# A change to a kernel

A Trainium2 kernel in raw Bass. Each change is traced through the code before it is run; then its result is given, and at the end why.

## The inputs

From the reference program:

~~~python
D_MODEL = 1024
BATCH = 1
SEQ = 1024
DEPTH = 1
GRID_W = 64
CTX_LEN = 256
HEAD_DIM = 64
N_Q_HEADS = 12
N_KV_HEADS = 4
Q_PER_KV = N_Q_HEADS // N_KV_HEADS
ATTN_WIDTH = N_Q_HEADS * HEAD_DIM
KV_WIDTH = N_KV_HEADS * HEAD_DIM
N_FOURIER_GROUPS = 4
FOURIER_GROUP_DIM = 64
FOURIER_WIDTH = N_FOURIER_GROUPS * FOURIER_GROUP_DIM
MIX_WIDTH = FOURIER_WIDTH + ATTN_WIDTH
IN_WIDTH = FOURIER_WIDTH + ATTN_WIDTH + 2 * KV_WIDTH
Q_BLOCK = 128
ROPE_BASE = 10000.0
N_EXPERTS = 16
EC_CAPACITY_FACTOR = 2
D_EXPERT = 2048
N_MOD = 6
NORM_EPS = 1e-6
kernel_name = "hymba_fnet_gqa_ec_moe_dit"
_drawn_inputs = setup_inputs
def setup_inputs(seed: int = 0) -> dict:
    key = jax.random.key(seed)
    ks = jax.random.split(key, 20)
    f32 = jnp.float32
    nrm = lambda k, shp, s: jax.random.normal(k, shp, f32) * s
    return {
        "x": nrm(ks[0], (BATCH, SEQ, D_MODEL), 1.0),
        "c": nrm(ks[1], (BATCH, D_MODEL), 1.0),
        "ctx": nrm(ks[2], (BATCH, CTX_LEN, D_MODEL), 1.0),
        "c_ctx": nrm(ks[3], (D_MODEL,), 1.0),
        "w_mod": nrm(ks[4], (DEPTH, D_MODEL, N_MOD * D_MODEL), 0.5 * D_MODEL ** -0.5),
        "b_mod": nrm(ks[5], (DEPTH, N_MOD * D_MODEL), 0.02),
        "norm_mix_g": 1.0 + nrm(ks[6], (DEPTH, D_MODEL), 0.1),
        "norm_ffn_g": 1.0 + nrm(ks[7], (DEPTH, D_MODEL), 0.1),
        "w_in": nrm(ks[8], (DEPTH, D_MODEL, IN_WIDTH), D_MODEL ** -0.5),
        "w_four": nrm(ks[9], (DEPTH, N_FOURIER_GROUPS, FOURIER_GROUP_DIM, FOURIER_GROUP_DIM), FOURIER_GROUP_DIM ** -0.5),
        "q_norm_g": 1.0 + nrm(ks[10], (DEPTH, HEAD_DIM), 0.1),
        "k_norm_g": 1.0 + nrm(ks[11], (DEPTH, HEAD_DIM), 0.1),
        "w_out": nrm(ks[12], (DEPTH, MIX_WIDTH, D_MODEL), MIX_WIDTH ** -0.5),
        "w_router": nrm(ks[13], (DEPTH, D_MODEL, N_EXPERTS), D_MODEL ** -0.5),
        "w_gate": nrm(ks[14], (DEPTH, N_EXPERTS, D_MODEL, D_EXPERT), D_MODEL ** -0.5),
        "w_up": nrm(ks[15], (DEPTH, N_EXPERTS, D_MODEL, D_EXPERT), D_MODEL ** -0.5),
        "w_down": nrm(ks[16], (DEPTH, N_EXPERTS, D_EXPERT, D_MODEL), D_EXPERT ** -0.5),
        "final_norm_g": 1.0 + nrm(ks[17], (D_MODEL,), 0.1),
    }
def setup_inputs(seed=0):
    import zlib
    import numpy as np
    out = dict(_drawn_inputs(seed))
    spreads = {}
    factors = {'ctx': 8.0,
     'c_ctx': 3.504,
     'b_mod': 4.156,
     'norm_mix_g': 4.409,
     'norm_ffn_g': 3.05,
     'q_norm_g': 8.0,
     'k_norm_g': 8.0}
    for name, (base, spread) in spreads.items():
        noise = np.random.default_rng([zlib.crc32(name.encode()), seed]).standard_normal(out[name].shape)
        drawn = base * np.exp(spread * noise) if base else spread * noise
        out[name] = __import__('jax').numpy.asarray(drawn.astype(out[name].dtype))
    for name, factor in factors.items():
        out[name] = (out[name] * factor).astype(out[name].dtype)
    return out
~~~

## The kernel

This version passes the check below. Parts that the changes do not touch are left out, as marked.

~~~python
from contextlib import ExitStack
import numpy as np
import concourse.bass as bass
from concourse import mybir
P = 128
D = 1024
N = 1024
L = 256
HD = 64
NQ, NKV = 12, 4
REP = NQ // NKV
FG, FD = 4, 64
FW = FG * FD
QW, KW = NQ * HD, NKV * HD
IN = FW + QW + 2 * KW
QK = QW + KW
# ... lines 17 to 23 left out
KD = D // P
TL, TC = N // P, L // P
TS = TL + TC
KEYS = N + L
HALF = N // 2 + 1
UC = 512
UM = 256
# ... lines 31 to 39 left out
def constants():
    n, m = np.arange(N)[:, None], np.arange(HALF)[None, :]
    turn = 2 * np.pi * ((n * m) % N) / N
# ... lines 43 to 45 left out
    two = np.eye(P // FD)
# ... lines 47 to 54 left out
    rope = np.stack([cos, sin]).astype(np.float32)
    return {"dft": dft, "chan": chan, "rope": rope}
def build(nc, a, out):
    ctx = ExitStack()
    def dram(name, shape, dt):
        return nc.dram_tensor(name, shape, dt, kind="Internal").ap()
    def sem(name):
        return ctx.enter_context(nc.semaphore(name))
    def sb(name, shape, dt=F32, where=ctx):
        return where.enter_context(nc.sbuf_tensor(name, shape, dt))
    x_d = a["x"].rearrange("b (t p) d -> (b t) p d", p=P)
    ctx_d = a["ctx"].rearrange("b (t p) d -> (b t) p d", p=P)
    out_d = out.rearrange("b (t p) d -> (b t) p d", p=P)
    w_mod = a["w_mod"][0].rearrange("(k p) n -> p k n", p=P)
    w_in = a["w_in"][0].rearrange("(k p) n -> p k n", p=P)
# ... lines 70 to 72 left out
    def row(v):
        return v.partition_broadcast(P)
    q_d = dram("q_scratch", [TL, P, NQ * 2 * P], F32)
    h2_d = dram("h2_scratch", [N, D], F32)
    acc_d = dram("acc_scratch", [N, D], F32)
    with ctx:
        psum = ctx.enter_context(nc.psum_tensor("banks", [P, 8, 512], F32))
        ident = sb("ident", [P, P])
        ones = sb("ones", [P, P])
        rows = sb("rows", [P, 4, D])
        G1, SH2, SC2, G2 = range(4)
        aff = sb("aff", [E, N])
        eps_c = sb("eps_c", [P, 2])
        K = ExitStack()
        ks = sb("ks", [P, NKV, KEYS], F32R, K)
        vs = sb("vs", [P, TS, NKV, 2, HD], F32R, K)
        f_tok = sb("f_tok", [P, TL, FW], F32, K)
        y_t = sb("y_t", [P, 2, N], F32, K)
        A = ExitStack()
        unit = [sb(f"unit{i}", [P, KD, UM], F32, A) for i in range(2)]
        win = sb("win", [P, KD, IN], F32, A)
        vec = sb("vec", [5 * KD, P], F32, A)
        c_sig = sb("c_sig", [P, KD, 2], F32, A)
        bg_col = sb("bg_col", [P, 3 * KD], F32, A)
        bm_col, g_col = bg_col[:, 0:2 * KD], bg_col[:, 2 * KD:3 * KD]
        mod_col = sb("mod_col", [P, 2, 2, KD], F32, A)
        xt = sb("xt", [P, D], F32, A)
        xn = sb("xn", [P, D], F32, A)
        junk = sb("junk", [P, D], mybir.dt.bfloat16, A)
        ht = [sb(f"ht{i}", [P, KD, P], F32, A) for i in range(2)]
        stat = sb("stat", [P, 4], F32, A)
        prj = sb("prj", [P, IN], F32, A)
        g_qk = sb("g_qk", [P, 2, HD], F32, A)
        rope = sb("rope", [P, 2, TL, HD], F32, A)
        sq = sb("sq", [P, QK], F32, A)
# ... lines 108 to 150 stand in the diff
            def _(sp):
                for r, v in ((0, a["c"].rearrange("b (k p) -> (b k) p", p=P)), (KD, a["c_ctx"].rearrange("(k p) -> k p", p=P)),
# ... lines 153 to 191 stand in the diff
                pool.memset(ones[:, :], 1.0)
                pool.memset(eps_c[:, 0:1], -0.5)
                pool.memset(eps_c[:, 1:2], EPS * D)
                pool.wait_ge(s["pool_order"], 1)
                pool.affine_select(out=ident[:, :], in_=ident[:, :], compare_op=ALU.not_equal, fill=1.0,
                                   base=0, pattern=[[-1, P]], channel_multiplier=1).then_inc(s["ident_done"], 1)
# ... lines 198 to 210 stand in the diff
                    after(pool, s["hl_done"], n)
                    pool.tensor_tensor(sq[:, c0:QK], prj[:, FW + c0:FW + QK], prj[:, FW + c0:FW + QK], ALU.mult).then_inc(s["pool_qk"], 1)
                    pool.tensor_copy(vs[:, n, :, 0, :], prj[:, FW + QK:IN].rearrange("p (h d) -> p h d", d=HD)).then_inc(s["pool_v"], 1)
                    if kind == "lat":
                        pool.tensor_copy(f_tok[:, n - TC, :], prj[:, 0:FW]).then_inc(s["f_done"], 1)
                    pool.wait_ge(s["ss16_done"], n + 1)
                    after(pool, s["hl_done"], n)
# ... lines 218 to 233 stand in the diff
                        act.wait_ge(s["cols_done"], 2)
                    j = 1 if kind == "ctx" else 0
                    for k in range(KD // 2):
                        i = act.activation(ht[par][:, k, :], psum[:, XT, k * P:(k + 1) * P], ACT.Identity,
                                           scale=mod_col[:, 0, j, k:k + 1], bias=mod_col[:, 1, j, k:k + 1])
                    i.then_inc(s["hTa"], 1)
                def two(n, par, kind):
                    act.wait_ge(s["proj_done"], n + 1)
                    c0 = 0 if kind == "lat" else FW + QW
                    after(act, s["pool_v"], n)
                    after(act, s["v_done"], n)
                    if not isinstance(n, int) or n > TC:
                        act.wait_ge(s["f_done"], n - TC)
                    pj = psum[:, PJ:PJ + 3, :].rearrange("p a n -> p (a n)")
                    act.activation(prj[:, c0:IN], pj[:, c0:IN], ACT.Copy).then_inc(s["prj_done"], 1)
                def three(n, par, kind):
# ... lines 250 to 267 stand in the diff
                def link(ins):
                    order[0] += 1
                    ins.then_inc(s["dve_order"], 1)
# ... lines 271 to 277 stand in the diff
                    link(dve.tensor_tensor(mod_col[:, 0, j, :], cols[:, 1, j, :], bg_col[:, KD:2 * KD], ALU.add))
                    i = dve.scalar_tensor_tensor(out=mod_col[:, 0, j, :], in0=mod_col[:, 0, j, :], scalar=1.0,
# ... lines 280 to 292 stand in the diff
                    for k in range(KD // 2, KD):
# ... lines 294 to 300 stand in the diff
                    if kind == "ctx":
                        base = first_order + n * CH["ctx"]
                    else:
                        base = first_order + TC * CH["ctx"] + (n - TC) * CH["lat"]
                    count = [0]
                    def chain(ins):
                        count[0] += 1
                        ins.then_inc(s["dve_order"], 1)
                        dve.wait_ge(s["dve_order"], base + count[0])
                    def hv(ap):
                        return ap.rearrange("p (h d) -> p h d", d=HD)
                    dve.wait_ge(s["prj_done"], n + 1)
                    dve.wait_ge(s["pool_v"], n + 1)
                    dve.tensor_tensor(vs[:, n, :, 1, :], hv(prj[:, FW + QK:IN]), vs[:, n, :, 0, :].bitcast(F32), ALU.subtract)
                    if kind == "lat":
                        dve.tensor_tensor(hv(qkn[:, 0:QW]), hv(prj[:, FW:FW + QW]),
                                          g_qk[:, 0, :].unsqueeze(1).broadcast_to([P, NQ, HD]), ALU.mult)
                    dve.tensor_tensor(hv(qkn[:, QW:QK]), hv(prj[:, FW + QW:FW + QK]),
                                      g_qk[:, 1, :].unsqueeze(1).broadcast_to([P, NKV, HD]), ALU.mult).then_inc(s["v_done"], 1)
                    dve.wait_ge(s["pool_qk"], n + 1)
                    dve.tensor_reduce(ss[:, 0, h0:NH], hv(sq[:, c0:QK]), AX, ALU.add).then_inc(s["ss16_done"], 1)
                    dve.wait_ge(s["rstd16_done"], n + 1)
                    chain(dve.tensor_tensor(hv(qkn[:, c0:QK]), hv(qkn[:, c0:QK]),
                                            ss[:, 0, h0:NH].unsqueeze(2).broadcast_to([P, nh, HD]), ALU.mult))
                    v = qkn
                    if kind == "lat":
                        t = n - TC
                        q5 = qkn[:, :].rearrange("p (h g s d) -> p h g s d", g=2, s=2, d=HD // 4)
                        r5 = rot[:, :].rearrange("p (h g s d) -> p h g s d", g=2, s=2, d=HD // 4)
                        for half in range(2):
                            tab = rope[:, 1, t, :].rearrange("p (g s d) -> p g s d", g=2, s=2)[:, :, half, :]
                            i = dve.tensor_tensor(r5[:, :, :, half, :], q5[:, :, :, 1 - half, :],
                                                  tab.unsqueeze(1).broadcast_to([P, NH, 2, HD // 4]), ALU.mult)
                        chain(i)
                        chain(dve.tensor_tensor(hv(qkn[:, :]), hv(qkn[:, :]),
                                                rope[:, 0, t, :].unsqueeze(1).broadcast_to([P, NH, HD]), ALU.mult))
                        chain(dve.tensor_tensor(rot[:, :], rot[:, :], qkn[:, :], ALU.add))
                        v = rot
                    if kind == "ctx":
                        after(dve, s["qkt_done"], n)
                    else:
                        after(dve, s["qkt_done"], (n - TC) * QTG + TC)
                    if kind == "lat":
                        vq = hv(v[:, 0:QW]).unsqueeze(2).broadcast_to([P, NQ, 2, HD])
                        dve.tensor_copy(hlq[:, :, 0, :, :], vq)
                    chain(dve.tensor_copy(hlk[:, :, 0, :], hv(v[:, QW:QK])))
                    if kind == "lat":
                        dve.tensor_tensor(hlq[:, :, 1, :, :], vq, hlq[:, :, 0, :, :].bitcast(F32), ALU.subtract)
# ... lines 349 to 375 stand in the diff
            @block.tensor
            def _(pe):
                pe.wait_ge(s["ident_done"], 1)
                pe.wait_ge(s["small_in"], 16 * 4)
                pe.transpose(psum[:, 6, 0:5 * KD], vec[:, :], ident[0:5 * KD, 0:5 * KD]).then_inc(s["vec_t"], 1)
# ... lines 381 to 393 stand in the diff
                    for k in range(KD):
                        i = pe.transpose(psum[:, XT + k // 4, (k % 4) * P:(k % 4 + 1) * P], xn[:, k * P:(k + 1) * P], ident[:, :])
                        if k % 4 == 3:
                            i.then_inc(s["xT_done"], 1)
# ... lines 398 to 444 stand in the diff
        K.close()
        nc_phase_m(nc, ctx, sem, sb, a, psum, ident, rows, aff, eps_c, h2_d, acc_d, w_gate, w_up, w_down, out_d)
def after(eng, sem_, v):
    if not (isinstance(v, int) and v <= 0):
        eng.wait_ge(sem_, v)
def nc_phase_b(nc, ctx, sem, sb, a, K, psum, ident, ones, rows, aff, eps_c, ks, vs, f_tok, y_t,
               q_d, h2_d, acc_d, x_d):
    G1, SH2, SC2, G2 = range(4)
    F = ExitStack()
    dft = sb("dft", [P, 2, TL, HALF + 1], F32, F)
    chan = sb("chan", [P, 3, P], F32, F)
    wf = sb("wf", [P, 2, P], F32, F)
    ab = sb("ab", [P, 2, 3, P], F32, F)
    gt = sb("gt", [P, 2, 2, HALF + 1], F32, F)
    s = {n: sem("f_" + n) for n in ("wf_zero", "chan_in", "dft_in", "ab_mm", "ab_done", "g_mm", "g_done", "y_mm", "y_done")}
    with nc.Block() as block:
        @block.sync
        def _(sp):
            for i in range(2):
# ... lines 464 to 485 left out
        def _(act):
            for c in range(2):
                for i in range(2):
                    act.wait_ge(s["g_mm"], 2 * c + i + 1)
                    act.activation(gt[:, c, i, 0:HALF - 1], psum[:, 2 * c + i, :], ACT.Copy).then_inc(s["g_done"], 1)
            for c in range(2):
                act.wait_ge(s["y_mm"], 3 * c + 1)
                act.activation(y_t[:, c, 0:HALF - 1], psum[:, 2 * c, :], ACT.Copy).then_inc(s["y_done"], 1)
# ... lines 494 to 541 left out
    s = {n: sem("b_" + n) for n in (
# ... lines 543 to 546 left out
    CH = [(0, 512), (512, 1024), (1024, KEYS)]
# ... lines 548 to 582 left out
    with nc.Block() as block:
        @block.sync
        def _(sp):
            sp.dma_start(wrt[:, :, :], a["w_router"][0].rearrange("(k p) e -> p k e", p=P)).then_inc(s["w_in"], 16)
            wo = a["w_out"][0]
            for g in range(NKV):
                half = (g % 2) * HD
                sp.dma_start(wout[half:half + HD, 3 * (g // 2):3 * (g // 2) + REP, :],
                             wo[FW + g * REP * HD:FW + (g + 1) * REP * HD, :].rearrange("(r p) n -> p r n", p=HD)).then_inc(s["w_in"], 16)
            sp.dma_start(wout[:, 6:8, :], wo[0:FW, :].rearrange("(k p) n -> p k n", p=P)).then_inc(s["w_in"], 16)
            def step(t, prev, cur):
                if cur:
                    after(sp, s["s_done"], t * NS)
                    sp.dma_start(qt[:, :, :, :].rearrange("p h a n -> p (h a n)").bitcast(F32), q_d[t]).then_inc(s["q_in"], 16)
                if prev:
                    after(sp, s["x2_done"], (t - 1) * 2)
                    sp.dma_start(xr[:, :], x_d[t - 1]).then_inc(s["x_in"], 16)
                    sp.wait_ge(s["x2_done"], t * 2)
                    sp.dma_start(acc_d.rearrange("(t p) d -> t p d", p=P)[t - 1], x2[:, :]).then_inc(s["x2_out"], 16)
                    sp.wait_ge(s["h2b"], t)
                    sp.dma_start(h2_d.rearrange("(t p) d -> t p d", p=P)[t - 1], h2[:, :]).then_inc(s["h2_out"], 16)
            schedule(step, sp)
            sp.wait_ge(s["x2_out"], 16 * TL)
            sp.wait_ge(s["h2_out"], 16 * TL)
        @block.gpsimd
        def _(pool):
            def step(t, prev, cur):
                use = use_numbers(prev, cur)
                if prev:
                    after(pool, s["x2_done"], 2 * (t - 1))
                    pool.tensor_copy(mix[:, 6:8, :], y_t[:, :, bass.ds((t - 1) * P, P)]).then_inc(s["ymix_done"], 1)
                for i in range(NQ):
                    if cur:
                        g, r = i // 3, i % 3
                        if r == 0:
                            if f"R{i}" in use:
                                pool.wait_ge(s["misc_mm"], misc(t, use[f"R{i}"]) + 1)
                        pool.wait_ge(s["rden_done"], NQ * t + i + 1)
                        pool.tensor_tensor(diag[g % 2][:, r, :], ident[:, :], rden[:, i:i + 1].broadcast_to([P, P]), ALU.mult).then_inc(s["diag_done"], 1)
                    if prev and i == 6:
                        pool.wait_ge(s["ss_done"], t)
                        pool.tensor_tensor(st2[:, 1:2], st2[:, 0:1], eps_c[:, 1:2], ALU.add).then_inc(s["mean"], 1)
                        pool.wait_ge(s["mean"], t)
                        pool.tensor_tensor(st2[:, 2:3], st2[:, 1:2], eps_c[:, 0:1], ALU.pow).then_inc(s["rstd_done"], 1)
            schedule(step, pool)
        @block.scalar
        def _(act):
            def step(t, prev, cur):
                use = use_numbers(prev, cur)
                fl = flushes(prev, cur)
                for i in range(NQ):
                    if i in fl:
# ... lines 635 to 637 left out
                        if fl[i] % 2 == 0:
                            act.activation(oth[0:HD, :], psum[HD:P, OB, 0:REP * P], ACT.Copy).then_inc(s["oth_done"], 1)
                        else:
                            act.activation(oth[HD:P, :], psum[0:HD, OB, 0:REP * P], ACT.Copy).then_inc(s["oth_done"], 1)
                        act.wait_ge(s["misc_mm"], misc(t, use[f"R{i}"]) + 1)
                        after(act, s["mix_done"], G)
                        act.activation(rbc[:, :], psum[:, MB, 0:REP * P], ACT.Copy).then_inc(s["misc_free"], 1)
                    ex = list(range(NCH)) if cur else []
                    its = items(i, prev, cur)
                    while ex or its:
                        if its:
# ... lines 649 to 653 left out
                            act.activation(pth[:, k % 4, :], psum[:, PTB + k % 2, 0:REP * P], ACT.Copy).then_inc(s["hi_done"], 1)
# ... lines 655 to 665 left out
                    if prev and i == 8:
                        act.wait_ge(s["misc_mm"], misc(t, use["HT0"]) + 1)
                        after(act, s["neg_done"], t - 1)
                        act.activation(h2t[:, 0:4, :].rearrange("p k n -> p (k n)"), psum[:, MB, :], ACT.Copy).then_inc(s["misc_free"], 1)
                    if prev and i == 9:
                        act.wait_ge(s["misc_mm"], misc(t, use["HT1"]) + 1)
                        act.activation(h2t[:, 4:8, :].rearrange("p k n -> p (k n)"), psum[:, MB, :], ACT.Copy).then_inc(s["misc_free"], 1)
# ... lines 673 to 680 left out
                    if prev and i == 11:
                        act.wait_ge(s["misc_mm"], misc(t, use["AF"]) + 1)
                        act.activation(aff[:, bass.ds((t - 1) * P, P)], psum[0:E, MB, 0:P], ACT.Copy).then_inc(s["misc_free"], 1)
            schedule(step, act)
        @block.vector
        def _(dve):
            def step(t, prev, cur):
# ... lines 688 to 690 left out
                base = 0 if isinstance(t, int) and t == 0 else PER0 + (t - 1) * PER
                count = [0]
                def chain(ins):
                    count[0] += 1
                    ins.then_inc(s["dve_order"], 1)
                    dve.wait_ge(s["dve_order"], base + count[0])
                for i in range(NQ):
# ... lines 698 to 705 left out
                    if i in fl:
                        G = 4 * t + fl[i]
                        par = fl[i] % 2
# ... lines 709 to 711 left out
                        dve.tensor_tensor(osum[h, :], psum[h, OB, 0:REP * P], oth[h, :], ALU.add).then_inc(s["osum_done"], 1)
# ... lines 713 to 729 left out
                    if prev and i in (4, 5):
# ... lines 731 to 733 left out
                        if j == 0:
                            dve.wait_ge(s["x_in"], 16 * t)
                            after(dve, s["x2_out"], 16 * (t - 1))
                            after(dve, s["h2a"], t - 1)
                        dve.tensor_tensor(x2[:, c], psum[:, MB, :], rows[:, G1, c], ALU.mult).then_inc(s["misc_free"], 1)
                        dve.wait_ge(s["misc_free"], misc(t, use[f"OP{j}"]) + 1)
                        dve.tensor_tensor(x2[:, c], x2[:, c], xr[:, c], ALU.add).then_inc(s["x2_done"], 1)
                    if prev and i == 6:
# ... lines 742 to 746 left out
                        dve.tensor_tensor(h2[:, :], h2[:, :], rows[:, SH2, :], ALU.add).then_inc(s["h2b"], 1)
# ... lines 748 to 757 left out
        def _(pe):
            pe.wait_ge(s["w_in"], 16 * 6)
            def step(t, prev, cur):
# ... lines 761 to 776 left out
                for i in range(NQ):
                    if cur:
                        for c, (lo, hi) in enumerate(CH):
# ... lines 780 to 784 left out
                            pe.matmul(o, qt[:, i, 1, :], ks[:, i // 3, lo:hi], start=False, stop=True).then_inc(s["s_done"], 1)
# ... lines 786 to 828 left out
                    if prev and i == 11:
                        misc_free("AF")
                        pe.transpose(psum[0:E, MB, 0:P], lg[:, 0, :], ident[:, :]).then_inc(s["misc_mm"], 1)
            schedule(step, pe)
    B.close()
def nc_phase_m(nc, ctx, sem, sb, a, psum, ident, rows, aff, eps_c, h2_d, acc_d, w_gate, w_up, w_down, out_d):
    G1, SH2, SC2, G2 = range(4)
    M = ExitStack()
    NU = 4
    CH = KD * UC // 2
    NJ = DE // UC
    unit = [sb(f"munit{i}", [P, KD * UC], F32, M) for i in range(NU)]
# ... lines 841 to 860 left out
    s = {n: sem("m_" + n) for n in (
# ... lines 862 to 864 left out
    unit_in = [sem(f"munit_in{i}") for i in range(NU)]
    NX = 4
    xa_in = [sem(f"xa_in{i}") for i in range(NX)]
    xa_out = [sem(f"xa_out{i}") for i in range(NX)]
# ... lines 869 to 872 left out
    with nc.Block() as block:
        @block.sync
        def _(sp):
            def load(e, k, src, cols):
                dst = unit[k % NU][:, :].rearrange("p (k n) -> p k n", n=cols)
# ... lines 878 to 883 left out
                sp.dma_start(dst, src).then_inc(unit_in[k % NU], 16)
# ... lines 885 to 904 left out
        def _(pool):
            pool.wait_ge(s["cols_done"], 2)
            pool.memset(carry[:, :], 0.0).then_inc(s["carried"], 1)
            def carrier(n):
                pool.wait_ge(s["carried"], n + 1)
                pool.tensor_tensor(carry[:, 1:2], carry[:, 0:1], carry[:, 0:1], ALU.add).then_inc(s["carried"], 1)
            def gather(e):
                after(pool, s["x_in"], 16 * e)
                pool.tensor_copy(idx_g[:, :], icol[:, bass.ds(e, 1)]).then_inc(s["idx_g"], 1)
# ... lines 914 to 916 left out
                pool.indirect_dma_start(out=xe[:, :], out_offset=None, in_=h2_d,
                                        in_offset=bass.IndirectOffsetOnAxis(ap=idx_g[:, 0:1], axis=0)).then_inc(s["x_in"], 16)
            def scatter(e):
                after(pool, s["y_out"], 16 * e)
                pool.tensor_copy(idx_s[:, :], icol[:, bass.ds(e, 1)])
                pool.tensor_copy(gate_s[:, :], gcol[:, bass.ds(e, 1)]).then_inc(s["sel_done"], 1)
# ... lines 923 to 925 left out
                pool.indirect_dma_start(out=acc_d, out_offset=bass.IndirectOffsetOnAxis(ap=idx_s[:, 0:1], axis=0),
                                        in_=ysc[:, :], in_offset=None, compute_op=ALU.add).then_inc(s["y_out"], 16)
# ... lines 928 to 934 left out
            for t in range(TL):
                pool.wait_ge(s["a_done"], t + 1)
                pool.tensor_tensor(fst[:, t, 1:2], fst[:, t, 0:1], eps_c[:, 1:2], ALU.add).then_inc(s["mean"], 1)
# ... lines 938 to 940 left out
        def _(act):
            def x_part(e, half):
                act.wait_ge(s["x_mm"], 2 * e + half + 1)
                after(act, s["up_mm"], NJ * e)
                act.activation(x_hi[:, 4 * half:4 * half + 4, :].rearrange("p k n -> p (k n)"), psum[:, XB, :], ACT.Copy).then_inc(s["x_a"], 1)
# ... lines 946 to 957 left out
            def turn(e, j):
                st = NJ * e + j
                act.wait_ge(s["ht_mm"], st + 1)
                if not (isinstance(e, int) and e == 0 and j < 2):
                    act.wait_ge(s["down_mm"], st - 1)
                act.activation(hidt[j % 2][:, :, :].rearrange("p k n -> p (k n)"), psum[:, HB, :], ACT.Copy).then_inc(s["ht_done"], 1)
# ... lines 964 to 998 left out
        def _(dve):
# ... lines 1000 to 1010 left out
            dve.tensor_copy(gcol[:, :], psum[:, 0, 0:E]).then_inc(s["cols_done"], 1)
            dve.tensor_copy(icol[:, :], psum[:, 1, 0:E]).then_inc(s["cols_done"], 1)
# ... lines 1013 to 1034 left out
            def expert(e, first, last):
                for j in range(NJ):
                    ahead = j < NJ - 1 or not last
# ... lines 1038 to 1063 left out
        def _(pe):
# ... lines 1065 to 1095 left out
            def turn(e, j):
                st = NJ * e + j
                pe.wait_ge(s["hid_done"], st + 1)
                after(pe, s["ht_done"], st)
                for k in range(4):
                    i = pe.transpose(psum[:, HB, k * P:(k + 1) * P], hid[j % 2][:, k * P:(k + 1) * P], ident[:, :])
                i.then_inc(s["ht_mm"], 1)
# ... lines 1103 to 1154 left out
~~~

## The check

Each version is built for the chip and then run in the instruction-level simulator with its race detector on. The run must end, and the outputs must be finite and agree with the reference within bounds. A version can fail by a data race, a semaphore race, a deadlock, NaN or inf, wrong values, a read of memory that it has not written, or a refusal by the build. The simulator fills memory that was never written with NaN and refuses most reads of bytes that still belong to an earlier tile.

## Change 1, to the kernel above

~~~diff
--- before.py
+++ after.py
@@ -108,43 +108,42 @@
         ss = sb("ss", [P, 4, NH], F32, A)
         qkn = sb("qkn", [P, QK], F32, A)
         rot = sq
-        c_wide = prj[:, 0:KD * P].rearrange("p (k n) -> p k n", n=P)
+        c_wide = xt[:, :].rearrange("p (k n) -> p k n", n=P)
         hlq = sb("hlq", [P, NQ, 2, 2, HD], F32R, A)
         hlk = sb("hlk", [P, NKV, 2, HD], F32R, A)
         qst = sb("qst", [P, NQ, 2, P], F32, A)
+        c_rows = qst[0:2, :, :, :].rearrange("p h a n -> p (h a n)")
+        row_unit = [unit[i][:, :, :] for i in range(2)] + [win[:, :, i * UM:(i + 1) * UM] for i in range(6)]
         s = {n: sem(n) for n in (
-            "ident_done", "f_done", "small_in", "tables_in", "vec_t", "silu_done", "wide_done", "cols_done",
+            "ident_done", "f_done", "small_in", "tables_in", "vec_t", "silu_done", "wide_done", "c_row_done", "c_col_done", "cols_done",
             "win_in", "x_in", "ss_done", "rstd_done", "xn_done", "xT_done", "hTa", "hTb", "proj_done",
             "prj_done", "pool_qk", "ss16_done", "rstd16_done", "hl_done", "pool_v", "v_done", "qkt_done",
             "qkt_act", "qkt_dve", "q_out", "row_mm", "row_done", "unit_used", "norm_row_in",
             "mean_done", "dve_order", "pool_order", "eps_done")}
         unit_in = [sem(f"unit_in{i}") for i in range(2)]
+        row_in = [sem(f"row_in{i}") for i in range(8)]
         NC_UNITS, NR_UNITS = 2 * D // UM, 4 * D // UM
-        def pipeline(eng, one, two, three, early=False):
-            def step(s_, par, first, mid, last):
-                if first:
-                    one(s_ + 1, 1 - par, first)
-                if last and early:
-                    three(s_ - 1, 1 - par, last)
-                if mid:
-                    two(s_, par, mid)
-                if last and not early:
-                    three(s_ - 1, 1 - par, last)
-            step(-1, 1, "ctx", None, None)
-            step(0, 0, "ctx", "ctx", None)
-            step(1, 1, "lat", "ctx", "ctx")
-            step(2, 0, "lat", "lat", "ctx")
-            step(3, 1, "lat", "lat", "lat")
-            step(4, 0, "lat", "lat", "lat")
+        def pipeline(eng, stages):
+            def step(s_, par):
+                for stage, ahead in stages:
+                    n = s_ + ahead
+                    if not isinstance(n, int):
+                        stage(n, (par + ahead) % 2, "lat")
+                    elif 0 <= n < TS:
+                        stage(n, n % 2, "ctx" if n < TC else "lat")
+            for s_ in range(-2, 4):
+                step(s_, s_ % 2)
             with eng.Fori(0, (TS - 6) // 2) as pair:
-                step(2 * pair + 5, 1, "lat", "lat", "lat")
-                step(2 * pair + 6, 0, "lat", "lat", "lat")
-            step(TS - 1, 1, None, "lat", "lat")
-            step(TS, 0, None, None, "lat")
+                step(2 * pair + 4, 0)
+                step(2 * pair + 5, 1)
+            for s_ in range(TS - 2, TS + 2):
+                step(s_, s_ % 2)
         def after(eng, sem_, v):
             if not (isinstance(v, int) and v <= 0):
                 eng.wait_ge(sem_, v)
         XT, PJ, QT = 0, 2, 5
+        ROW_BANKS = (0, 1, 7, 2, 3, 4)
+        EARLY = 5
         QTG = 7
         with nc.Block() as block:
             @block.sync
@@ -153,39 +152,47 @@
                              (2 * KD, a["b_mod"][0][0:2 * D].rearrange("(k p) -> k p", p=P)),
                              (4 * KD, a["norm_mix_g"][0].rearrange("(k p) -> k p", p=P))):
                     sp.dma_start(vec[r:r + v.shape[0], :], v).then_inc(s["small_in"], 16)
+                sp.dma_start(xt[:, :], ctx_d[0]).then_inc(s["x_in"], 16)
                 for u in range(NC_UNITS):
                     if u >= 2:
                         sp.wait_ge(s["unit_used"], u - 1)
                     sp.dma_start(unit[u % 2][:, :, :], w_mod[:, :, u * UM:(u + 1) * UM]).then_inc(unit_in[u % 2], 16)
-                    if u == 1:
+                for c in (2, 1, 0):
+                    sp.dma_start(win[:, :, c * 512:(c + 1) * 512], w_in[:, :, c * 512:(c + 1) * 512]).then_inc(s["win_in"], 16)
+                    if c == 2:
                         sp.dma_start(g_qk[:, 0, :], row(a["q_norm_g"][0])).then_inc(s["tables_in"], 16)
                         sp.dma_start(g_qk[:, 1, :], row(a["k_norm_g"][0])).then_inc(s["tables_in"], 16)
-                        sp.dma_start(rope[:, :, :, :], a["rope"].rearrange("a (t p) d -> p a t d", p=P)).then_inc(s["tables_in"], 16)
-                def one(n, par, kind):
-                    after(sp, s["xn_done"], n)
+                        sp.dma_start(rope[:, :, :, :], a["rope"].rearrange("a (t p) d -> p a t d", p=P)).then_inc(s["q_out"], 16)
+                def mod_unit(u):
+                    sp.dma_start(row_unit[u % 8], w_mod[:, :, (NC_UNITS + u) * UM:(NC_UNITS + u + 1) * UM]).then_inc(row_in[u % 8], 16)
+                def prep(n, par, kind):
+                    if isinstance(n, int) and n == 0:
+                        return
                     src = ctx_d[n] if kind == "ctx" else x_d[n - TC]
+                    sp.wait_ge(s["xn_done"], n)
                     sp.dma_start(xt[:, :], src).then_inc(s["x_in"], 16)
-                    if isinstance(n, int) and n == 0:
-                        sp.dma_start(win[:, :, :], w_in).then_inc(s["win_in"], 16)
-                def two(n, par, kind):
-                    pass
+                    if isinstance(n, int) and n == TC + 1:
+                        sp.dma_start(rows[:, :, :].rearrange("p a d -> p (a d)"), row(a["b_mod"][0][2 * D:6 * D])).then_inc(s["norm_row_in"], 16)
+                        sp.wait_ge(s["unit_used"], NC_UNITS)
+                        mod_unit(0)
+                        mod_unit(1)
                 def three(n, par, kind):
                     if kind == "lat":
-                        t = n - TC
-                        sp.wait_ge(s["qkt_act"], (n + 1) * 4)
-                        sp.wait_ge(s["qkt_dve"], t * 3 + 3)
-                        sp.dma_start(q_d[t], qst[:, :, :, :].rearrange("p h a n -> p (h a n)")).then_inc(s["q_out"], 16)
-                pipeline(sp, one, two, three)
-                sp.dma_start(rows[:, :, :].rearrange("p a d -> p (a d)"), row(a["b_mod"][0][2 * D:6 * D])).then_inc(s["norm_row_in"], 16)
-                sp.wait_ge(s["hl_done"], TS)
-                sp.dma_start(sq[:, 0:D], row(a["norm_ffn_g"][0])).then_inc(s["norm_row_in"], 16)
-                for u in range(NC_UNITS, NC_UNITS + NR_UNITS):
-                    if u < NC_UNITS + 2:
-                        sp.wait_ge(s["unit_used"], u - 1)
-                    else:
-                        sp.wait_ge(s["row_mm"], u - 1 - NC_UNITS)
-                    sp.dma_start(unit[u % 2][:, :, :], w_mod[:, :, u * UM:(u + 1) * UM]).then_inc(unit_in[u % 2], 16)
-                sp.wait_ge(s["q_out"], 16 * TL)
+                        dst, count = q_d[n - TC], (n + 1) * 4
+                        sp.wait_ge(s["qkt_act"], count)
+                        sp.wait_ge(s["qkt_dve"], count)
+                        sp.dma_start(dst, qst[:, :, :, :].rearrange("p h a n -> p (h a n)")).then_inc(s["q_out"], 16)
+                    if isinstance(n, int) and n == TS - 2:
+                        sp.wait_ge(s["proj_done"], TS)
+                        for u in range(2, 8):
+                            mod_unit(u)
+                        sp.wait_ge(s["xT_done"], 2 * TS)
+                        sp.dma_start(xn[:, :], row(a["norm_ffn_g"][0])).then_inc(s["norm_row_in"], 16)
+                pipeline(sp, ((prep, 2), (three, -2)))
+                for u in range(8, NR_UNITS):
+                    sp.wait_ge(s["row_mm"], u - 7)
+                    mod_unit(u)
+                sp.wait_ge(s["q_out"], 16 * (TL + 1))
             @block.gpsimd
             def _(pool):
                 pool.memset(ident[:, :], 0.0).then_inc(s["pool_order"], 1)
@@ -198,13 +205,13 @@
                 pool.memset(ss[:, 2, :], -0.5)
                 pool.memset(ss[:, 3, :], EPS * HD).then_inc(s["eps_done"], 1)
                 pool.wait_ge(s["eps_done"], 1)
-                def one(n, par, kind):
+                def prep(n, par, kind):
                     pool.wait_ge(s["ss_done"], n + 1)
                     after(pool, s["xn_done"], n)
                     pool.tensor_tensor(stat[:, 1:2], stat[:, 0:1], eps_c[:, 1:2], ALU.add).then_inc(s["mean_done"], 1)
                     pool.wait_ge(s["mean_done"], n + 1)
                     pool.tensor_tensor(stat[:, 2:3], stat[:, 1:2], eps_c[:, 0:1], ALU.pow).then_inc(s["rstd_done"], 1)
-                def two(n, par, kind):
+                def norm(n, par, kind):
                     c0 = 0 if kind == "lat" else QW
                     h0 = c0 // HD
                     pool.wait_ge(s["prj_done"], n + 1)
@@ -218,16 +225,20 @@
                     pool.tensor_tensor(ss[:, 1, h0:NH], ss[:, 0, h0:NH], ss[:, 3, h0:NH], ALU.add).then_inc(s["eps_done"], 1)
                     pool.wait_ge(s["eps_done"], n + 2)
                     pool.tensor_tensor(ss[:, 0, h0:NH], ss[:, 1, h0:NH], ss[:, 2, h0:NH], ALU.pow).then_inc(s["rstd16_done"], 1)
-                pipeline(pool, one, two, lambda n, par, kind: None)
+                pipeline(pool, ((norm, -1), (prep, 2)))
             @block.scalar
             def _(act):
                 act.wait_ge(s["vec_t"], 1)
                 act.activation(c_sig[:, :, :].rearrange("p k j -> p j k"),
                                psum[:, 6, 0:2 * KD].rearrange("p (j k) -> p j k", k=KD), ACT.Silu).then_inc(s["silu_done"], 1)
-                def one(n, par, kind):
+                for u in range(NC_UNITS):
+                    act.wait_ge(s["unit_used"], u + 1)
+                    act.activation(c_rows[:, u * UM:(u + 1) * UM], psum[0:2, u % 2, 0:UM], ACT.Copy).then_inc(s["c_row_done"], 1)
+                def prep(n, par, kind):
                     act.wait_ge(s["x_in"], 16 * (n + 1))
                     after(act, s["rstd_done"], n)
                     act.activation(junk[:, :], xt[:, :], ACT.Square, accum_out=stat[:, 0:1]).then_inc(s["ss_done"], 1)
+                def turn(n, par, kind):
                     act.wait_ge(s["xT_done"], 2 * n + 1)
                     after(act, s["proj_done"], n - 1)
                     if isinstance(n, int) and n == 0:
@@ -250,18 +261,17 @@
                     base = (n - TC) * QTG + TC
                     if kind == "ctx":
                         act.wait_ge(s["qkt_done"], n + 1)
-                        act.activation(ks[:, :, bass.ds(n * P, P)],
-                                       psum[:, QT + 0, :].rearrange("p (h n) -> p h n", n=P), ACT.Copy).then_inc(s["qkt_act"], 4)
+                        act.activation(ks[:, 0:2, bass.ds(n * P, P)],
+                                       psum[:, QT, 0:2 * P].rearrange("p (h n) -> p h n", n=P), ACT.Copy).then_inc(s["qkt_act"], 4)
                         return
-                    if not (isinstance(n, int) and n == TC):
-                        act.wait_ge(s["q_out"], (n - TC) * 16)
+                    act.wait_ge(s["q_out"], (n - TC + 1) * 16)
                     for j in range(0, QTG, 2):
                         act.wait_ge(s["qkt_done"], base + j + 1)
                         src = psum[:, QT, :].rearrange("p (h n) -> p h n", n=P)
                         dst = ks[:, :, bass.ds(n * P, P)] if j == 0 else \
                             qst[:, 2 * (j - 1):2 * j, :, :].rearrange("p h a n -> p (h a) n")
                         act.activation(dst, src, ACT.Copy).then_inc(s["qkt_act"], 1)
-                pipeline(act, one, two, three)
+                pipeline(act, ((three, -2), (turn, 1), (prep, 2), (two, 0)))
             @block.vector
             def _(dve):
                 order = [0]
@@ -271,7 +281,7 @@
                     dve.wait_ge(s["dve_order"], order[0])
                 dve.wait_ge(s["silu_done"], 1)
                 link(dve.tensor_copy(bg_col[:, :], psum[:, 6, 2 * KD:5 * KD]))
-                dve.wait_ge(s["unit_used"], NC_UNITS)
+                dve.wait_ge(s["c_col_done"], 1)
                 cols = psum[:, 7, 0:4 * KD].rearrange("p (m k j) -> p m j k", k=KD, j=2)
                 for j in range(2):
                     dve.tensor_tensor(mod_col[:, 1, j, :], cols[:, 0, j, :], bg_col[:, 0:KD], ALU.add)
@@ -280,13 +290,13 @@
                                                  in1=g_col, op0=ALU.add, op1=ALU.mult)
                     i.then_inc(s["cols_done"], 1)
                 dve.wait_ge(s["cols_done"], 2)
-                dve.wait_ge(s["tables_in"], 16 * 3)
                 first_order = order[0]
                 CH = {"lat": 5, "ctx": 2}
-                def one(n, par, kind):
+                def prep(n, par, kind):
                     dve.wait_ge(s["rstd_done"], n + 1)
                     after(dve, s["xT_done"], 2 * n)
                     dve.tensor_scalar(xn[:, :], xt[:, :], stat[:, 2:3], ROOT, ALU.mult, ALU.mult).then_inc(s["xn_done"], 1)
+                def turn(n, par, kind):
                     dve.wait_ge(s["xT_done"], 2 * n + 2)
                     after(dve, s["proj_done"], n - 1)
                     j = 1 if kind == "ctx" else 0
@@ -294,7 +304,13 @@
                         i = dve.tensor_scalar(ht[par][:, k, :], psum[:, XT + 1, (k - KD // 2) * P:(k - KD // 2 + 1) * P],
                                               mod_col[:, 0, j, k:k + 1], mod_col[:, 1, j, k:k + 1], ALU.mult, ALU.add)
                     i.then_inc(s["hTb"], 1)
-                def two(n, par, kind):
+                def norm(n, par, kind):
+                    if isinstance(n, int) and n == 0:
+                        dve.wait_ge(s["tables_in"], 16 * 2)
+                        dve.wait_ge(s["q_out"], 16)
+                    if isinstance(n, int) and n == TS - 2:
+                        dve.wait_ge(s["xn_done"], TS)
+                        dve.tensor_copy(c_wide, c_sig[:, :, 0:1].broadcast_to([P, KD, P])).then_inc(s["wide_done"], 1)
                     c0 = 0 if kind == "lat" else QW
                     h0 = c0 // HD
                     nh = NH - h0
@@ -349,27 +365,27 @@
                     dve.tensor_tensor(hlk[:, :, 1, :], hv(v[:, QW:QK]), hlk[:, :, 0, :].bitcast(F32), ALU.subtract).then_inc(s["hl_done"], 1)
                     assert count[0] == CH[kind]
                 def three(n, par, kind):
+                    base = (n - TC) * QTG + TC
                     if kind == "ctx":
+                        dve.wait_ge(s["qkt_done"], n + 1)
+                        dve.tensor_copy(ks[:, 2:4, bass.ds(n * P, P)],
+                                        psum[:, QT + 1, 0:2 * P].rearrange("p (h n) -> p h n", n=P)).then_inc(s["qkt_dve"], 4)
                         return
-                    base = (n - TC) * QTG + TC
-                    if not (isinstance(n, int) and n == TC):
-                        dve.wait_ge(s["q_out"], (n - TC) * 16)
+                    dve.wait_ge(s["q_out"], (n - TC + 1) * 16)
                     for j in range(1, QTG, 2):
                         dve.wait_ge(s["qkt_done"], base + j + 1)
                         dve.tensor_copy(qst[:, 2 * (j - 1):2 * j, :, :].rearrange("p h a n -> p (h a n)"),
-                                        psum[:, QT + 1, :]).then_inc(s["qkt_dve"], 1)
-                pipeline(dve, one, two, three, early=True)
-                dve.wait_ge(s["f_done"], TL)
-                dve.tensor_copy(c_wide, c_sig[:, :, 0:1].broadcast_to([P, KD, P])).then_inc(s["wide_done"], 1)
+                                        psum[:, QT + 1, :]).then_inc(s["qkt_dve"], 2 if j == QTG - 2 else 1)
+                pipeline(dve, ((three, -2), (turn, 1), (norm, -1), (prep, 2)))
                 dve.wait_ge(s["norm_row_in"], 32)
                 end = first_order + TC * CH["ctx"] + TL * CH["lat"]
                 order[0] = end
                 for u in range(NR_UNITS):
                     r = rows[:, u * UM // D, u * UM % D:u * UM % D + UM]
                     dve.wait_ge(s["row_mm"], u + 1)
-                    i = dve.tensor_tensor(r, psum[:, u % 2, 0:UM], r, ALU.add).then_inc(s["row_done"], 1)
+                    i = dve.tensor_tensor(r, psum[:, ROW_BANKS[u % 6], 0:UM], r, ALU.add).then_inc(s["row_done"], 1)
                 dve.wait_ge(s["row_done"], NR_UNITS)
-                dve.scalar_tensor_tensor(out=rows[:, SC2, :], in0=rows[:, SC2, :], scalar=1.0, in1=sq[:, 0:D],
+                dve.scalar_tensor_tensor(out=rows[:, SC2, :], in0=rows[:, SC2, :], scalar=1.0, in1=xn[:, :],
                                          op0=ALU.add, op1=ALU.mult).then_inc(s["row_done"], 1)
                 dve.wait_ge(s["row_done"], NR_UNITS + 1)
                 dve.tensor_scalar(rows[:, SC2, :], rows[:, SC2, :], ROOT, None, ALU.mult)
@@ -381,13 +397,17 @@
                 pe.wait_ge(s["silu_done"], 1)
                 for u in range(NC_UNITS):
                     pe.wait_ge(unit_in[u % 2], 16 * (u // 2 + 1))
-                    for j in range(UM // P):
-                        col = (u * (UM // P) + j) * 2
-                        for k in range(KD):
-                            i = pe.matmul(psum[:, 7, col:col + 2], unit[u % 2][:, k, j * P:(j + 1) * P], c_sig[:, k, :],
-                                          start=(k == 0), stop=(k == KD - 1))
+                    if u >= 2:
+                        pe.wait_ge(s["c_row_done"], u - 1)
+                    for k in range(KD):
+                        i = pe.matmul(psum[0:2, u % 2, 0:UM], c_sig[:, k, :], unit[u % 2][:, k, :],
+                                      start=(k == 0), stop=(k == KD - 1))
                     i.then_inc(s["unit_used"], 1)
-                def one(n, par, kind):
+                pe.wait_ge(s["c_row_done"], NC_UNITS)
+                for b in range(2 * KD):
+                    i = pe.transpose(psum[:, 7, 2 * b:2 * b + 2], c_rows[:, b * P:(b + 1) * P], ident[0:2, 0:2])
+                i.then_inc(s["c_col_done"], 1)
+                def turn(n, par, kind):
                     pe.wait_ge(s["xn_done"], n + 1)
                     after(pe, s["hTa"], n)
                     after(pe, s["hTb"], n)
@@ -398,47 +418,54 @@
                 def two(n, par, kind):
                     pe.wait_ge(s["hTa"], n + 1)
                     pe.wait_ge(s["hTb"], n + 1)
-                    if isinstance(n, int) and n == 0:
-                        pe.wait_ge(s["win_in"], 16)
+                    if isinstance(n, int) and n in (0, TC):
+                        pe.wait_ge(s["win_in"], 16 if n == 0 else 48)
                     after(pe, s["prj_done"], n)
                     for c in ((1, 0, 2) if kind == "lat" else (2,)):
                         for k in range(KD):
                             i = pe.matmul(psum[:, PJ + c, :], ht[par][:, k, :], win[:, k, c * 512:(c + 1) * 512],
                                           start=(k == 0), stop=(k == KD - 1))
                     i.then_inc(s["proj_done"], 1)
+                def mod_row(u):
+                    if u == 0:
+                        pe.wait_ge(s["wide_done"], 1)
+                        pe.wait_ge(s["hTa"], TS)
+                        pe.wait_ge(s["hTb"], TS)
+                    if u == 3:
+                        pe.wait_ge(s["prj_done"], TS)
+                    pe.wait_ge(row_in[u % 8], 16 * (u // 8 + 1))
+                    if u >= 6:
+                        pe.wait_ge(s["row_done"], u - 5)
+                    for k in range(KD):
+                        i = pe.matmul(psum[:, ROW_BANKS[u % 6], 0:UM], c_wide[:, k, :], row_unit[u % 8][:, k, :],
+                                      start=(k == 0), stop=(k == KD - 1))
+                    i.then_inc(s["row_mm"], 1)
                 def three(n, par, kind):
+                    if isinstance(n, int) and n == TS - 1:
+                        for u in range(EARLY):
+                            mod_row(u)
                     pe.wait_ge(s["hl_done"], n + 1)
                     q32 = hlq[:, :, :, :, :].rearrange("p h a b d -> p (h a b d)").bitcast(F32)
                     k32 = hlk[:, :, :, :].rearrange("p h a d -> p (h a d)").bitcast(F32)
                     for j in range(QTG if kind == "lat" else 1):
-                        if j % 2 == 0:
-                            if j == 0:
-                                after(pe, s["qkt_act"], n * 4)
-                            else:
-                                pe.wait_ge(s["qkt_act"], n * 4 + j // 2)
-                        elif j == 1:
-                            after(pe, s["qkt_dve"], (n - TC) * 3)
-                        else:
-                            pe.wait_ge(s["qkt_dve"], (n - TC) * 3 + j // 2)
+                        if j == 0:
+                            after(pe, s["qkt_act"], n * 4)
+                            after(pe, s["qkt_dve"], n * 4)
+                        elif j % 2 == 0:
+                            pe.wait_ge(s["qkt_act"], n * 4 + j // 2)
+                        elif j > 1:
+                            pe.wait_ge(s["qkt_dve"], n * 4 + j // 2)
                         for b in range(4):
                             if j == 0:
                                 src = k32[:, b * P:(b + 1) * P]
                             else:
                                 src = q32[:, (4 * (j - 1) + b) * P:(4 * (j - 1) + b + 1) * P]
-                            i = pe.transpose(psum[:, QT + j % 2, b * P:(b + 1) * P], src, ident[:, :])
+                            bank, col = (QT + b // 2, b % 2) if kind == "ctx" else (QT + j % 2, b)
+                            i = pe.transpose(psum[:, bank, col * P:(col + 1) * P], src, ident[:, :])
                         i.then_inc(s["qkt_done"], 1)
-                pipeline(pe, one, two, three)
-                pe.wait_ge(s["wide_done"], 1)
-                for u in range(NR_UNITS):
-                    pe.wait_ge(unit_in[u % 2], 16 * ((u + NC_UNITS) // 2 + 1))
-                    if u >= 2:
-                        pe.wait_ge(s["row_done"], u - 1)
-                    else:
-                        pe.wait_ge(s["hTa"], TS)
-                        pe.wait_ge(s["hTb"], TS)
-                    for k in range(KD):
-                        i = pe.matmul(psum[:, u % 2, 0:UM], c_wide[:, k, :], unit[u % 2][:, k, :], start=(k == 0), stop=(k == KD - 1))
-                    i.then_inc(s["row_mm"], 1)
+                pipeline(pe, ((three, -2), (turn, 1), (two, 0)))
+                for u in range(EARLY, NR_UNITS):
+                    mod_row(u)
         A.close()
         nc_phase_b(nc, ctx, sem, sb, a, K, psum, ident, ones, rows, aff, eps_c, ks, vs, f_tok, y_t,
                    q_d, h2_d, acc_d, x_d)
~~~

### Trace

1. Hunks in order.
- Buffers: `c_wide` moves from `prj` to `xt`. `c_rows` is a view of `qst[0:2]`. `row_unit` has eight slots: two `unit` buffers and six 256-column slices of `win`. New semaphores are `c_row_done`, `c_col_done` and `row_in0..7`. `pipeline` takes (stage, ahead) pairs. `ROW_BANKS` is (0,1,7,2,3,4) and `EARLY` is 5.
- SP: `xt` is loaded early. `win` comes in three DMAs on `win_in`. `rope` signals `q_out`. `rows`, the first eight mod units and `norm_ffn_g` (into `xn`) load inside the pipeline.
- Pool: stages (norm,-1), (prep,2).
- ACT: eight row copies into `c_rows`; turn and prep are split; ctx K evacuation is halved.
- DVE: waits on `c_col_done`; `c_wide` is built in norm(TS-2); ctx K halves are copied; `qkt_dve` is recounted.
- PE: row-form matmuls into banks 0/1, transposes into bank 7, `mod_row`, and new `qkt` waits.

2. Pipeline trips. TC=2, TL=8, TS=10. The static steps are s=-2..3, the loop makes two trips giving s=4,5,6,7, and the tail is s=8..11. For ahead 2, n runs 0..5, then 6..9 in the loop. For ahead -2, n is 0,1 at s=2,3, then 2..5 in the loop, then 6..9. Every stage therefore runs for n=0..9 once. The special cases include n=0, TC and TC+1 for prep and two, TS-2 for norm (s=9), TS-2 for SP three (s=10) and TS-1 for PE three (s=11). All of them arrive as Python ints. The parity is n%2 throughout.

3. Does the new column route give the old layout? PE writes `psum[0:2, u % 2, 0:UM]` from stationary `c_sig[:, k, :]` (128x2) and moving `unit` (128x256). For u>=2 it waits `c_row_done >= u-1`, so at u=2 the copy of u=0 is finished. ACT fills `c_rows` columns 0..2047 of 3072. After `c_row_done` 8, sixteen transposes of [2,128] write columns 2b, 2b+1 of bank 7. With b = m*8+k this matches "(m k j)". The transposes do not accumulate. DVE reads after `c_col_done`. ACT's first write to `qst` comes in three(TC), long after its `cols_done` wait in turn(0), which closes the reuse.

4. Is `xt` free when `c_wide` is written? norm(8) runs at s=9 and waits `xn_done >= 10`. The last xn was computed at s=7 from the last `xt` load, and ACT's Square of that tile precedes its rstd. No later x load exists. PE waits `wide_done` in `mod_row(0)`. The bytes are free.

5. Mod units. `mod_unit(0)` and `(1)` follow `unit_used` 8. Units 2..7 overwrite `win` after `proj_done` 10, and 1536/256 = 6 slices fit. `row_in` has one semaphore per slot; `16 * (u // 8 + 1)` is 16 for u=0..7 and 32 for u=8..15. The reload of u=8 waits `row_mm` 1, and u=15 waits 8. Each slot has one load in flight. `xn` is overwritten after `xT_done` 20, so its last transposes are done. `norm_row_in` is waited at 32, the full total of its two DMAs.

6. Row banks. u=0..2 use 0,1,7 after `hTa` and `hTb` reach 10, which also puts them after the reads of bank 7. u=3..5 use PJ banks 2,3,4 after `prj_done` 10. For u=6, `row_done` 1 frees bank 0. DVE adds only after its pipeline, and only u=0..4 are issued before the last three, so none of these five needs `row_done`. Could PE at s=11 block SP? Units 3 and 4 are issued in SP three(8), which needs only `qkt` counts 36. No cycle.

7. QT counts. `qkt_act` gains 4 per tile: 4 for ctx, and j=0,2,4,6 for lat. `qkt_dve` gains 4 per tile: 4 for ctx, and 1+1+2 for j=1,3,5. At n=2, j=0 waits 8 and 8; j=2 waits act 9; j=3 waits dve 9; j=5 waits dve 10; j=6 waits act 11. For ctx, heads 0,1 go to bank 5 and heads 2,3 to bank 6, read by ACT and DVE respectively. The j=0 wait on both covers j=1. SP's wait on (n+1)*4 of each covers the whole `qst`.

8. Deadlock, middle trip s=4. PE runs three(2), turn(5), two(4). DVE runs three(2), turn(5), norm(3), prep(6). Pool runs norm(3), prep(6). ACT runs three(2), turn(5), prep(6), two(4). PE three(2) needs `hl_done` 3, from DVE norm(2) at s=3. DVE norm(3) needs `qkt_done` for tile 2 (9), which PE three(2) gives with help from ACT and DVE three(2), both issued first. Pool prep(6) follows norm(3), which needs ss16 from DVE norm(3), issued ahead of DVE prep(6). ACT two(4) waits `v_done` 4 and `f_done` 2, from norm(3). SP prep(6) waits `xn_done` 6, from DVE prep(5) at s=3. Nothing waits on a later step.

9. `q_out` with rope. norm(0) waits 16, and rope is then the only increment outstanding. The first store is issued after `qkt_act` 12, which ACT reaches after its own wait `q_out >= 16`. Each later store follows the earlier store's completion in the same way, so the counts are unambiguous.

10. `win_in`. SP issues, with no wait between them, `for c in (2, 1, 0)` three DMAs, each `.then_inc(s["win_in"], 16)`. PE then does `pe.wait_ge(s["win_in"], 16 if n == 0 else 48)`. Which increments can meet 16? At n=0 only chunk c=2 is wanted, and it was issued first, but chunks 1 and 0 raise the same semaphore. The Trainium skill's DMA page says that completion is not FIFO per issuing engine. It also says that two DMAs in flight sharing one semaphore can satisfy the earlier threshold with the later one's early engine completions. All 128 partitions give k=16, so for example eight increments from c=2 plus eight from c=1 reach 16 while part of `win[:, :, 1024:1536]` is unwritten. `hTa` and `hTb` for n=0 concern `ht` only, and `tables_in` is waited by DVE in norm(0), which follows this matmul's result. The matmul of two(0) reads that chunk, and the wait alone does not order it after the write.

11. Is 48 sound? It is the full total, so n=TC is safe. Of the waits on `win_in`, the n=1 ctx matmul inherits only the 16 wait. The other shared counters close: `small_in` at 64 and `tables_in` at 32 are waited at their totals, and `x_in` has one load in flight because each next load waits `xn_done`.

12. Weighing. Banks, counts, slot reuse and stage order close. The one place that this trace leaves open is step 10: a prefix wait of 16 on a semaphore that three unordered DMAs raise. A detector that treats same-queue DMAs as ordered would let it through, and values would then be right. The forecast is a semaphore race on `win_in`, with the unordered read of `win` as its consequence.

Verdict before the run: it fails with a semaphore race (chance of passing: 37 in 100).

### Result

The version passed the check.

## Why change 1 passed

A near version deadlocked:

~~~text
DeadlockException: Deadlock detected!
simulate(): machine quiescent with 21 timeline(s) still parked — deadlock:
  Core 0: ACT waits for PE, PE waits for ACT.
  The program has branches, so an instruction said to be still to come may never run.
  Core 0: ACT is stuck at I-457 (RegisterAlu, just before kernel.py:248): xT_done (Sem115) is 10 and must be >= 11. PE I-1400 (Matmult, kernel.py:415) would add 1, but comes 28 instructions after I-1362, where PE is stuck; 5 more instructions would add to it.
  Core 0: PE is stuck at I-13
~~~

From that version to this one:

~~~diff
--- before.py
+++ after.py
@@ -272,5 +272,5 @@
                             qst[:, 2 * (j - 1):2 * j, :, :].rearrange("p h a n -> p (h a) n")
                         act.activation(dst, src, ACT.Copy).then_inc(s["qkt_act"], 1)
-                pipeline(act, ((turn, 1), (three, -2), (prep, 2), (two, 0)))
+                pipeline(act, ((three, -2), (turn, 1), (prep, 2), (two, 0)))
             @block.vector
             def _(dve):
@@ -377,5 +377,5 @@
                         dve.tensor_copy(qst[:, 2 * (j - 1):2 * j, :, :].rearrange("p h a n -> p (h a n)"),
                                         psum[:, QT + 1, :]).then_inc(s["qkt_dve"], 2 if j == QTG - 2 else 1)
-                pipeline(dve, ((turn, 1), (three, -2), (norm, -1), (prep, 2)))
+                pipeline(dve, ((three, -2), (turn, 1), (norm, -1), (prep, 2)))
                 dve.wait_ge(s["norm_row_in"], 32)
                 end = first_order + TC * CH["ctx"] + TL * CH["lat"]
~~~

The easiest place to break is step s=4, the first with a latent tile in `three`. PE runs `((three, -2), (turn, 1), (two, 0))`, so its `three(2)` comes before its `turn(5)`. In `three(2)`, j=2 waits `qkt_act` 9 and j=3 waits `qkt_dve` 9; after the two context tiles each counter is 8. The ninth increments come from ACT's and DVE's own `three(2)`. `pipeline(act, ((three, -2), (turn, 1), (prep, 2), (two, 0)))` and the matching DVE line issue that first, so the banks are evacuated.

The near version put `(turn, 1)` first on both engines. ACT's `turn(5)` needs `xT_done` 2*5+1 = 11, and the message shows it at 10, five tiles done. PE would raise it only in its `turn(5)`, after the I-1362 where it is stuck. The message is cut before naming PE's wait, but it says `PE waits for ACT`, and by the code the first count that PE lacks from ACT ahead of its `turn(5)` is `qkt_act` 9. DVE alone in the old order would likely also stop (not run): its `turn(5)` waits for 12 while PE's j=3 needs `qkt_dve` 9. Context tiles escape because their `three` has only j=0, whose counts come from an earlier step. The rule comes from the code: queues run in order, so two engines deadlock when each waits for a count that the other gives only behind its own wait.

The trace in hindsight. Step 10 decided the forecast. It took `pe.wait_ge(s["win_in"], 16 if n == 0 else 48)` as a fault that the check would report, and step 12 itself noted that a detector ordering same-queue DMAs would let it through. The run reported nothing: step 10 overlooked PE's `xn_done` wait in `turn(1)`, which comes before `two(0)`. The printed code does not show how the detector treats such DMAs.

The page and the pass agree here. The Trainium skill's DMA page says that DMAs in flight on one semaphore can meet an early threshold before the first has landed, but PE's wait for `xn_done` 2 in `turn(1)`, ahead of `two(0)`, follows ACT's wait for `x_in` 32, raised by a load that SP issues after the three `win` loads. By that page each engine's increment lands only after its earlier writes, so the full count of that 16-engine load shows that `win` has landed; no chip run is shown.

Step 8 was right: "ACT and DVE three(2), both issued first" is exactly what the near version lost; step 12 counted stage order as closed, but let step 10 decide. Step 6 lists units 3 and 4 as issued in SP `three(8)`; unit 2 is issued there too, with the same waits. Its claim that this needs only `qkt` counts 36 is false: `sp.wait_ge(s["proj_done"], TS)` stands before those loads. PE's `two(9)` raises that count at s=9, so the conclusion of no cycle still holds.

To carry over. When pipeline stages are reordered per engine, list each engine's stage order at the first step where every stage is active with a latent tile in `three`, and check that no engine waits on a later stage of another that is itself held by the first engine's later stage.
